# A change to a kernel

A Trainium2 kernel in Tile. Each change is traced through the code before it is run; then its result is given, and at the end why.

## The inputs

From the reference program:

~~~python
D_MODEL = 1024
BATCH = 1
SEQ = 512
DEPTH = 2
N_MIXERS = 2
HEAD_DIM = 64
ATTN_HEADS = D_MODEL // HEAD_DIM
ATTN_WIDTH = ATTN_HEADS * HEAD_DIM
DILATED_GROUPS = ((128, 1), (512, 4), (2048, 16))
N_GROUPS_A = len(DILATED_GROUPS)
ATTN_IN_COLS = 3 * N_GROUPS_A * ATTN_WIDTH + ATTN_WIDTH
REL_BUCKETS = 32
REL_MAX_DIST = 2048
SSM_WIDTH = D_MODEL
SSM_GROUP = 16
SSM_N_GROUPS = SSM_WIDTH // SSM_GROUP
SSM_STATE = 64
N_ATTN_LAYERS = (DEPTH + 1) // 2
N_SSM_LAYERS = DEPTH // 2
EPS = 1e-6
NEG = -1e30
DEPTH_2 = 4
N_MIXERS_2 = 3
N_A = (DEPTH_2 + 2) // N_MIXERS_2
N_B = (DEPTH_2 + 1) // N_MIXERS_2
N_C = DEPTH_2 // N_MIXERS_2
DA_HEADS = 8
DA_HEAD_DIM = 64
DA_QK = 2 * DA_HEADS * DA_HEAD_DIM
DA_V = DA_HEADS * 2 * DA_HEAD_DIM
HG_EXPAND = 128
HG_HEADS = D_MODEL // HG_EXPAND
HG_KDIM = HG_EXPAND
HG_VDIM = D_MODEL // HG_HEADS
HG_FDIM = HG_HEADS * HG_KDIM
HG_CHUNK = 64
SW_Q_HEADS = 16
SW_KV_HEADS = 2
SW_HEAD_DIM = 64
SW_GROUP = SW_Q_HEADS // SW_KV_HEADS
def setup_inputs(seed=0):
    out = dict(first_inputs(seed))
    for name, value in second_inputs(seed + 1).items():
        if name != "x":
            out[name + "_2"] = value
    return out
def setup_inputs(seed=0):
    import zlib
    import numpy as np
    out = dict(_drawn_inputs(seed))
    spreads = {}
    factors = {'ssm_a_re': 8.0,
     'ssm_b_glu': 8.0,
     'hg_lower_bound_2': 8.0,
     'da_subln_2': 8.0,
     'hg_gnorm_2': 8.0,
     'sw_sinks_2': 8.0}
    for name, (base, spread) in spreads.items():
        noise = np.random.default_rng([zlib.crc32(name.encode()), seed]).standard_normal(out[name].shape)
        drawn = base * np.exp(spread * noise) if base else spread * noise
        out[name] = jnp.asarray(drawn.astype(out[name].dtype))
    for name, factor in factors.items():
        out[name] = (out[name] * factor).astype(out[name].dtype)
    return out
~~~

## The kernel

This version passes the check below. Parts that the changes do not touch are left out, as marked.

~~~python
import math
from contextlib import ExitStack
from itertools import chain
import numpy as np
import concourse.bass as bass
import concourse.tile as tile
from concourse import mybir
from concourse._compat import with_exitstack
F32 = mybir.dt.float32
F32R = mybir.dt.float32r
ACTF = mybir.ActivationFunctionType
ALU = mybir.AluOpType
AX = mybir.AxisListType
P = 128
S = 512
D = 1024
TB = S // P
KT = D // P
ALPHA = 8.0 ** 0.25
BIG = 1e30
def run(steps):
    for _ in steps:
        pass
def together(active, n):
    for _ in range(n):
        for g in list(active):
            if next(g, active) is active:
                active.remove(g)
        yield
def weave(main, fill, n, of, after=0):
    i = j = 0
    for _ in main:
        i += 1
        while j < n and j * of < (i - after) * n:
            j += 1
            next(fill, None)
class Core:
    def __init__(self, ctx, tc):
        self.tc = tc
        nc = self.nc = tc.nc
        def pool(name, bufs, **k):
            return ctx.enter_context(tc.tile_pool(name=name, bufs=bufs, **k))
        PS = bass.MemoryType.PSUM
        self.const = pool("const", 1)
        self.wraw = pool("wraw", 2)
        self.whi = pool("whi", 3)
        self.wlo = pool("wlo", 3)
        self.t2p = pool("t2p", 8)
        self.gp = pool("gp", 16)
        self.pp = None
        self.sm = pool("sm", 4)
        self.dram = pool("dram", 1, space=bass.MemoryType.DRAM)
        self.ps_mm = pool("ps_mm", 3, space=PS)
        self.ps_sc = pool("ps_sc", 2, space=PS)
        self.ps_tr = pool("ps_tr", 2, space=PS)
        self.ps_av = pool("ps_av", 1, space=PS)
        self.n = 0
        ones = self.const.tile([P, P], F32, name="ones")
        self.ident = self.const.tile([P, P], F32, name="ident")
        nc.gpsimd.memset(ones, 1.0)
        nc.gpsimd.affine_select(out=self.ident, in_=ones, pattern=[[-1, P]], compare_op=ALU.is_equal,
                                fill=0.0, base=0, channel_multiplier=1)
        self.mhalf = self.const.tile([P, 4], F32, name="mhalf")
        nc.gpsimd.memset(self.mhalf, -0.5)
        self.xh = self.const.tile([P, KT, S], F32R, name="xh")
        self.xl = self.const.tile([P, KT, S], F32R, name="xl")
# ... lines 67 to 72 stand in the diff
    def close_tables(self):
        while self.bg is not None:
            self.tick()
        self.side.close()
        self.pp = self.side.enter_context(self.tc.tile_pool(name="pp", bufs=6, side="right"))
    def tb1(self, shape, name, bufs=1, tag=None):
        return self.tb.tile(shape, F32, tag=tag or name, name=self.nm(name), bufs=bufs)
    def tick(self):
        self.ticks += 1
        if self.bg is None or self.ticks <= 1:
            return
        if next(self.bg, True):
            self.bg = None
    def nm(self, s):
        self.n += 1
        return f"{s}_{self.n}"
    def g(self, shape, dt=F32, name="g", pool=None):
        return (pool or self.gp).tile(shape, dt, tag="g", name=self.nm(name))
    def t2(self, shape, dt=F32, name="t"):
        return self.t2p.tile(shape, dt, tag="t2", name=self.nm(name))
    def small(self, shape, name, bufs=None):
        return self.sm.tile(shape, F32, tag=name, name=self.nm(name), bufs=bufs)
    def psum(self, shape, pool, name="ps"):
        return pool.tile(shape, F32, tag="ps", name=self.nm(name))
    def bcast(self, vec, name="bc"):
        t = self.g([P, vec.shape[0]], name=name, pool=self.pp)
        self.nc.sync.dma_start(out=t, in_=vec.partition_broadcast(P))
        return t
    def split(self, src, hi, lo):
# ... lines 102 to 107 stand in the diff
            n = w.shape[1]
            self.nc.sync.dma_start(out=raw[:, :, c:c + n], in_=w.rearrange("(k p) c -> p k c", p=P))
            c += n
        hi = self.whi.tile([P, kt, cols], F32R, tag="w", name=self.nm("wh"))
        lo = self.wlo.tile([P, kt, cols], F32R, tag="w", name=self.nm("wl"))
        self.split(raw, hi, lo)
        return hi, lo
    def mm3(self, ps, a, b, start, stop):
        nc = self.nc
        nc.tensor.matmul(ps, lhsT=a[0], rhs=b[0], start=start, stop=False)
        nc.tensor.matmul(ps, lhsT=a[0], rhs=b[1], start=False, stop=False)
        nc.tensor.matmul(ps, lhsT=a[1], rhs=b[0], start=False, stop=stop)
    def xT(self, k, sl):
        return self.xh[:, k, sl], self.xl[:, k, sl]
    def projF(self, *a, **k):
        run(self.projF_steps(*a, **k))
    def projF_steps(self, pieces, cols, epi, X=None):
        X = X or self.xT
        wh, wl = self.chunk(pieces, KT, cols)
        for m in range(cols // P):
            ps = self.psum([P, S], self.ps_mm, "mm")
            ms = slice(m * P, m * P + P)
            for k in range(KT):
                self.mm3(ps, (wh[:, k, ms], wl[:, k, ms]), X(k, slice(0, S)), k == 0, k == KT - 1)
                if k == KT // 2 - 1:
                    yield
            epi(m, ps)
            yield
    def projF_halves(self, *a, **k):
        run(self.projF_halves_steps(*a, **k))
    def projF_halves_steps(self, ws, epis):
        ch = [self.chunk(w if isinstance(w, list) else [w], KT, 256) for w in ws]
        pss = [[self.psum([P, S], pool, "mm") for m in range(2)] for pool in (self.ps_sc, self.ps_mm)]
        for hf in range(2):
            ts = slice(hf * 256, hf * 256 + 256)
            for c in range(2):
                for m in range(2):
                    ms = slice(m * P, m * P + P)
                    for k in range(KT):
                        self.mm3(pss[c][m][:, ts], (ch[c][0][:, k, ms], ch[c][1][:, k, ms]), self.xT(k, ts),
                                 k == 0, k == KT - 1)
                    if hf == 1:
                        epis[c](m, pss[c][m])
                    yield
    def projT(self, *a):
        run(self.projT_steps(*a))
    def projT_steps(self, w, epi):
        toks = [slice(i * P, i * P + P) for i in range(TB)]
        wh, wl = self.chunk([w], KT, 256)
        for tp in range(2):
            ps = self.psum([P, 2, 256], self.ps_mm, "mm")
            for j in range(2):
                for k in range(KT):
                    self.mm3(ps[:, j, :], self.xT(k, toks[2 * tp + j]), (wh[:, k, :], wl[:, k, :]),
                             k == 0, k == KT - 1)
                if j == 0:
                    yield
            epi(tp, ps)
            yield
    def down(self, *a, **k):
        run(self.down_steps(*a, **k))
    def down_steps(self, X, w, epi):
        ch = [self.chunk([w[:, n * 512:n * 512 + 512]], 4, 512) for n in range(2)]
        for tb in range(TB):
            for n in range(2):
                ps = self.psum([P, 512], self.ps_mm, "mm")
                for k in range(4):
                    self.mm3(ps, X(k, slice(tb * P, tb * P + P)), (ch[n][0][:, k, :], ch[n][1][:, k, :]),
                             k == 0, k == 3)
                epi(tb, n, ps)
                yield
# ... lines 179 to 191 left out
    def sigmoid(self, out, x):
        A = self.nc.scalar.activation
        A(out=out, in_=x, func=ACTF.Exp, scale=-1.0)
        A(out=out, in_=out, func=ACTF.Ln, bias=1.0)
# ... lines 196 to 204 left out
    def moments(self, x):
        st = self.small([P, 2, 6], "bnst")
        mv = self.small([P, 2], "bnmv")
        for c in range(2):
            self.nc.vector.bn_stats(out=st[:, c, :], in_=x[:, c * 512:(c + 1) * 512])
        self.nc.vector.bn_aggr(out=mv, in_=st)
# ... lines 211 to 214 left out
    def rms_rstd(self, x, ms=None):
        if ms is None:
# ... lines 217 to 231 left out
    def residual(self, tb, n, ps, first):
        sl = slice(n * 512, n * 512 + 512)
        h = self.h[tb]
        if first:
# ... lines 236 to 239 left out
    def out_proj(self, G, w, ln_g, ln_b):
        yield from self.down_steps(G, w[0:512], lambda tb, n, ps: self.residual(tb, n, ps, True))
        gb, bb = self.bcast(ln_g, "lng"), self.bcast(ln_b, "lnb")
        def epi(tb, n, ps):
# ... lines 244 to 247 left out
        yield from self.down_steps(lambda k, ts: G(4 + k, ts), w[512:], epi)
    def ffn(self, w_up, w_down, ln_g, ln_b, p, w_ple):
        nc = self.nc
        us = {}
        def up(st):
            us[st] = []
            def epi(m, ps):
                if m == 0:
                    us[st].append((self.g([P, 2, S], F32R, "uh"), self.g([P, 2, S], F32R, "ul")))
# ... lines 257 to 260 left out
                self.split(u, us[st][-1][0][:, m, :], us[st][-1][1][:, m, :])
            ws = [w_up[:, st * 512 + c * 256:st * 512 + c * 256 + 256] for c in range(2)]
            if st == 0:
                self.projF_halves(ws, [epi, epi])
            else:
                for w in ws:
                    self.projF([w], 256, epi)
        def down(st, done=None):
            def epi(tb, n, ps):
                self.residual(tb, n, ps, st == 0)
                if done and n == 1:
                    done(tb)
            self.down(lambda k, ts: (us[st][k // 2][0][:, k % 2, ts], us[st][k // 2][1][:, k % 2, ts]),
                      w_down[st * 512:st * 512 + 512], epi)
            del us[st]
        up(0)
        for st in range(1, 8):
            up(st)
            down(st - 1)
        pp = self.ple_prepare(p)
# ... lines 281 to 300 left out
    def ple_product(self, ph, pl, w_ple):
        wh, wl = self.chunk([w_ple], 2, 1024)
        e = [self.g([P, D], name="ple") for _ in range(TB)]
        for tb in range(TB):
            ts = slice(tb * P, tb * P + P)
            for n in range(2):
                ns = slice(n * 512, n * 512 + 512)
                ps = self.psum([P, 512], self.ps_sc, "mm")
                for k in range(2):
                    self.mm3(ps, (ph[:, k, ts], pl[:, k, ts]), (wh[:, k, ns], wl[:, k, ns]), k == 0, k == 1)
                self.nc.scalar.copy(e[tb][:, ns], ps)
        return e
    def ple(self, e, w_gate, last, out=None):
        nc = self.nc
        for c in range(4):
            cs = slice(c * 256, c * 256 + 256)
            def epi(tp, ps):
# ... lines 318 to 327 left out
            self.projT(w_gate[:, cs], epi)
    def bias_operands(self, rel_bias, onehot, L):
# ... lines 330 to 332 left out
        nc.scalar.dma_start(out=rb[0:32, :], in_=rel_bias)
# ... lines 334 to 353 left out
    def pair_scores(self, products, bias, lo, nm, l, seed):
        nc = self.nc
        ps = self.psum([P, 2, 256], self.ps_sc, "sc")
        s = self.t2([P, 2, 256], name="s")
        for e in range(2):
            products(e, ps[:, e, :])
            nc.vector.tensor_tensor_reduce(out=s[:, e, lo:], in0=ps[:, e, :256 - lo], in1=bias[:, e, lo:], scale=1.0,
                                           scalar=seed[:, e:e + 1] if seed is not None else 3e38,
                                           op0=ALU.add, op1=ALU.min, accum_out=nm[:, e:e + 1])
            nc.scalar.activation(out=s[:, e, lo:], in_=s[:, e, lo:], func=ACTF.Exp, scale=-1.0,
                                 bias=nm[:, e:e + 1], accum_out=l[:, e:e + 1])
        return s
    def pair_turn(self, s, lo, copy):
        ps = self.psum([P, 2, 2, P], self.ps_tr, "tr")
# ... lines 368 to 386 left out
    def dilated(self, w_in, d1, g_out, rest):
        nc = self.nc
        def col(which, g, q):
            c0 = which * 3072 + g * 1024 + q * 256
            return w_in[:, c0:c0 + 256]
# ... lines 392 to 396 left out
        def project_v(qd, g, t):
            t["v", g] = V = self.g([P, TB, 256], name="v")
            if g == 0:
                yield from self.projT_steps(col(2, 0, qd),
                                            lambda tp, ps: nc.scalar.copy(V[:, 2 * tp:2 * tp + 2, :], ps))
                return
            def epi(m, ps):
# ... lines 404 to 411 left out
            yield from self.projF_steps([col(2, g, qd)], 256, epi)
        def with_late(steps):
            while True:
                n = len(late)
                if next(steps, steps) is steps:
# ... lines 417 to 421 left out
        def project_q(qd, g, t):
# ... lines 423 to 426 left out
            def epi(m, ps):
# ... lines 428 to 430 left out
            yield from self.projF_steps([col(0, g, qd)], 256, epi)
        def project_k(qd, g, t):
            t["k", g] = K = self.g([P, 2, S], name="k")
            yield from self.projF_steps([col(1, g, qd)], 256,
                                        lambda m, ps: nc.vector.tensor_copy(dst(K, m, g), view(ps, g)))
        def project_z(qd, t):
            t["z"] = zs = self.g([P, 2, S], name="zs")
            yield from self.projF_steps([w_in[:, 9216 + qd * 256:9472 + qd * 256]], 256,
                                        lambda m, ps: self.silu(zs[:, m, :], ps))
        def bias(qd, t):
            t["b0"] = self.g([P, 4, 256], name="b0")
            self.bias_tile(t["b0"], d1, 4 * qd, 4, 127, 256)
        def attend(qd, g, t):
            st = t["st", g] = self.small([P, TB, 2, 4], f"st{g}", 2)
# ... lines 445 to 449 left out
            def scores(i):
                u, m = divmod(i, 2)
                us, hs = slice(u * P, u * P + P), slice(2 * m, 2 * m + 2)
                def products(e, ps):
                    if g == 0:
                        k0 = max(0, u - 1) * P
                        nc.tensor.matmul(ps[:, :u * P + P - k0], lhsT=t["q", 0][m][:, e, us],
                                         rhs=t["k", 0][:, m, k0:u * P + P], start=True, stop=True)
                        return
                    for i in range(2):
                        nc.tensor.matmul(ps[:, i * P:i * P + P], lhsT=t["q", 1 + i][m][:, e, us],
                                         rhs=t["k", 1 + i][:, m, us], start=True, stop=True)
                return self.pair_scores(products, b[:, hs, :], lo(i), st[:, u, 0, hs], st[:, u, 1, hs], None)
# ... lines 463 to 480 left out
        def merge(qd, t):
            st0, st1, O0, O1, zs = t["st", 0], t["st", 1], t["O", 0], t["O", 1], t["z"]
# ... lines 483 to 486 left out
            for i, (st, other, O) in enumerate(sides):
# ... lines 488 to 498 left out
            for x8, (st, other, O) in zip(x8s, sides):
# ... lines 500 to 504 left out
                nc.vector.tensor_tensor(out=mn, in0=st[:, :, 0, :], in1=po[:, :, 0, :], op=ALU.min)
                nc.vector.tensor_tensor(out=e[:, 0], in0=mn, in1=st[:, :, 0, :], op=ALU.subtract)
                nc.vector.tensor_tensor(out=e[:, 1], in0=mn, in1=po[:, :, 0, :], op=ALU.subtract)
                nc.scalar.activation(out=e, in_=e, func=ACTF.Exp)
                den = self.small([P, TB, 4], "den", 2)
                nc.vector.tensor_tensor(out=den, in0=e[:, 1], in1=po[:, :, 1, :], op=ALU.mult)
                nc.vector.tensor_tensor(out=mn, in0=e[:, 0], in1=st[:, :, 1, :], op=ALU.mult)
                nc.vector.tensor_tensor(out=den, in0=den, in1=mn, op=ALU.add)
                nc.vector.reciprocal(out=den, in_=den)
                nc.vector.tensor_tensor(out=den, in0=den, in1=e[:, 0], op=ALU.mult)
                Ov = O.rearrange("p u (h d) -> p (u h) d", d=64)
                nc.vector.tensor_tensor(out=Ov, in0=Ov,
                                        in1=den.rearrange("p u (h o) -> p (u h) o", o=1).to_broadcast([P, 16, 64]),
                                        op=ALU.mult)
            yield
            for m in range(2):
                ms = slice(m * P, m * P + P)
                p0 = self.psum([P, TB, P], self.ps_tr, "tr")
                p1 = self.psum([P, TB, P], self.ps_tr, "tr")
                for u in range(TB):
                    self.trans(p0[:, u, :], O0[:, u, ms])
                for u in range(TB):
                    self.trans(p1[:, u, :], O1[:, u, ms])
                t = self.t2([P, S])
                nc.scalar.copy(t, p0.rearrange("p u t -> p (u t)"))
                tv = t.rearrange("p (j r) -> p r j", r=4)
                nc.vector.tensor_tensor(out=tv, in0=tv, in1=p1, op=ALU.add)
                nc.vector.tensor_tensor(out=t, in0=t, in1=zs[:, m, :], op=ALU.mult)
                self.split(t, hi[:, m, :], lo[:, m, :])
                yield
        now = {}
        bias(0, now)
        for f in (project_v, project_q, project_k):
            run(f(0, 0, now))
        for qd in range(4):
            nxt = {}
            fill = with_late(chain(*(f(qd, g, now) for g in (1, 2) for f in (project_v, project_q, project_k))))
            weave(attend(qd, 0, now), fill, 24, 9)
            run(fill)
            for n in "qkv":
                del now[n, 0]
            if qd < 3:
                fill = chain(project_z(qd, now), project_v(qd + 1, 0, nxt), project_q(qd + 1, 0, nxt))
                weave(attend(qd, 1, now), fill, 12, 10)
                run(fill)
                bias(qd + 1, nxt)
                fill = project_k(qd + 1, 0, nxt)
                weave(merge(qd, now), fill, 4, 4)
                run(fill)
                now = nxt
        self.close_tables()
# ... lines 556 to 562 stand in the diff
        for tb in range(TB):
            rs = self.rms_rstd(self.h[tb])
            nc.vector.scalar_tensor_tensor(out=self.h[tb], in0=self.h[tb], scalar=rs, in1=gb,
                                           op0=ALU.mult, op1=ALU.mult)
# ... lines 567 to 573 stand in the diff
        self.h = [self.g([P, D], name="h", pool=pool) for _ in range(TB)]
        for tb in range(TB):
            queue.dma_start(out=self.h[tb], in_=x[tb * P:tb * P + P])
# ... lines 577 to 583 stand in the diff
        for st in range(2):
            if st == 1:
                gb = self.bcast(post_g)
                nb = self.bcast(next_g) if next_g is not None else None
                self.load_h(x, nc.gpsimd, pool=self.pp if nb is None else None)
            def epi(tb, n, ps):
                sl = slice(n * 512, n * 512 + 512)
                if st == 0:
                    nc.scalar.copy(y[tb][:, sl], ps)
                    return
                nc.vector.tensor_tensor(out=y[tb][:, sl], in0=y[tb][:, sl], in1=ps, op=ALU.add)
                if n == 0:
                    ms[tb] = self.small([P, 2], "ms")
                self.mean_sq(y[tb][:, sl], ms[tb][:, n:n + 1])
                if n == 0:
                    return
                rs = self.rms_rstd(y[tb], ms[tb])
                h = self.h[tb]
                nc.vector.scalar_tensor_tensor(out=y[tb], in0=y[tb], scalar=rs, in1=gb, op0=ALU.mult, op1=ALU.mult)
                nc.vector.tensor_tensor(out=h, in0=h, in1=y[tb], op=ALU.add)
                if nb is None:
                    self.to_x(h, tb)
                    return
                if spill is not None:
                    nc.gpsimd.dma_start(out=spill[tb * P:tb * P + P], in_=h)
# ... lines 609 to 615 stand in the diff
        nc.gpsimd.dma_start(out=lt, in_=lam.partition_broadcast(P))
        lam2 = self.small([P, 2], "lam2", 1)
        junk = self.t2([P, 2, 64], name="lj")
        for i in range(2):
            nc.vector.tensor_tensor_reduce(out=junk[:, i, :], in0=lt[:, 2 * i, :], in1=lt[:, 2 * i + 1, :], scale=1.0,
                                           scalar=0.0, op0=ALU.mult, op1=ALU.add, accum_out=lam2[:, i:i + 1])
        nc.scalar.activation(out=lam2, in_=lam2, func=ACTF.Exp)
        nlam = self.small([P, 1], "nlam", 1)
        nc.vector.tensor_tensor(out=nlam, in0=lam2[:, 1:2], in1=lam2[:, 0:1], op=ALU.subtract)
        nc.vector.tensor_scalar(out=nlam, in0=nlam, scalar1=-lam_init, scalar2=None, op0=ALU.add)
        sub = self.small([P, 128], "sub", 1)
        nc.gpsimd.dma_start(out=sub, in_=subln.partition_broadcast(P))
        nc.vector.tensor_scalar(out=sub, in0=sub, scalar1=1.0 - lam_init, scalar2=None, op0=ALU.mult)
        def project(qd, out):
            cs = lambda i, n: w_in[:, i * 1024 + qd * 256 + n.start:i * 1024 + qd * 256 + n.stop]
            V = self.g([P, TB, 256], name="v")
            yield from self.projT_steps(cs(2, slice(0, 256)),
                                        lambda tp, ps: nc.scalar.copy(V[:, 2 * tp:2 * tp + 2, :], ps))
            for m in range(2):
                bt = self.g([P, 2, S], name="bt")
                self.bias_tile(bt, d2, 4 * qd + 2 * m, 2, 127, S)
                q, kh, kl = (self.g([P, 2, S], F32R, n) for n in ("q", "kh", "kl"))
                epi = lambda i, ps: (self.pack_k(ps, kh, kl) if i else self.pack_q(ps, q))
                ms = slice(m * P, m * P + P)
                yield from self.projF_steps([cs(0, ms), cs(1, ms)], 256, epi)
                out.append((bt, q, kh, kl, V))
        def scores(bt, Q, Kh, Kl, V, u, m):
            nk = u * P + P
            nm, l = self.small([P, 2], "nm"), self.small([P, 2], "l")
            ss = []
            for e in range(2):
                ps = self.psum([P, S], self.ps_sc, "sc")
                s = self.t2([P, S], name="s")
                self.packed_scores(ps[:, :max(nk, 256)], Q[:, e, u * P:nk], Kh[:, e, :], Kl[:, e, :],
                                   slice(0, max(nk, 256)))
                nc.vector.tensor_tensor_reduce(out=s[:, :nk], in0=ps[:, :nk], in1=bt[:, e, S - nk:], scale=1.0,
                                               scalar=3e38, op0=ALU.add, op1=ALU.min, accum_out=nm[:, e:e + 1])
                nc.scalar.activation(out=s[:, :nk], in_=s[:, :nk], func=ACTF.Exp, scale=-1.0,
                                     bias=nm[:, e:e + 1], accum_out=l[:, e:e + 1])
                ss.append(s)
            r1, f2 = self.small([P, 2], "r1"), self.small([P, 1], "f2")
            nc.vector.reciprocal(out=r1, in_=l)
            nc.vector.tensor_tensor(out=f2, in0=l[:, 0:1], in1=r1[:, 1:2], op=ALU.mult)
            nc.vector.tensor_tensor(out=f2, in0=f2, in1=nlam, op=ALU.mult)
            a = ss[0]
            nc.vector.scalar_tensor_tensor(out=a[:, :nk], in0=ss[1][:, :nk], scalar=f2, in1=a[:, :nk],
                                           op0=ALU.mult, op1=ALU.add)
# ... lines 663 to 680 left out
        def attend(qd, qkv):
            late, ots = {}, {}
            for i in range(8 + 3):
# ... lines 684 to 694 left out
                if i >= 4 and i % 2 == 0:
                    m, w = divmod(i // 2 - 2, 2)
                    ts = slice(256 * w, 256 * w + 256)
                    self.put(ots.pop(i // 2 - 2), *(g[:, m, ts] for g in g_out[qd]))
                yield
        self.heads_by_quarters(project, attend, rest, 14, 11, 0, 1)
    def put(self, ot, hi, lo):
        ps = self.psum([P, 2, P], self.ps_tr, "tr")
# ... lines 703 to 721 left out
        self.nc.tensor.matmul(ps, lhsT=q, rhs=kh[:, ks], start=True, stop=False)
        self.nc.tensor.matmul(ps, lhsT=q, rhs=kl[:, ks], start=False, stop=True)
    def heads_by_quarters(self, project, attend, rest, n, period, tail, after):
        qkv, active = [], []
        run(project(0, qkv))
        for qd in range(4):
            nxt = []
            fill = project(qd + 1, nxt) if qd < 3 else rest
# ... lines 730 to 734 left out
            run(fill)
            qkv = nxt
    def swa(self, w_in, sinks, d2, g_out, rest):
# ... lines 738 to 750 left out
        k0, k1 = w_in[:, 1024:1088], w_in[:, 1088:1152]
        def project(qd, out):
# ... lines 753 to 755 left out
            w, q_epi = [w_in[:, qd * 256:qd * 256 + 256]], lambda m, ps: self.pack_q(ps, Q[m])
            if qd:
                yield from self.projF_steps(w, 256, q_epi)
            else:
                yield from self.projF_halves_steps([[k0, k0, k1, k1], w], [
                    lambda m, ps: self.split(ps, Kh[:, m, :], Kl[:, m, :]), q_epi])
                yield from self.projF_steps([w_in[:, 1152:1280]], 128, v_epi)
            out += b0, Q
        def attend(qd, bq):
# ... lines 765 to 787 left out
            def values(i, pt):
# ... lines 789 to 796 left out
                if m == 1:
                    us = slice(u * P, u * P + P)
                    self.split(po.pop(u), g_out[qd][0][:, :, us], g_out[qd][1][:, :, us])
            return self.attend_pairs(8, scores, lo, values)
        self.heads_by_quarters(project, attend, rest, 20, 10, 0, 0)
    def pairs(self):
        return [(self.g([P, 2, S], F32R, "gh"), self.g([P, 2, S], F32R, "gl")) for _ in range(4)]
    def of_pairs(self, G):
        return lambda k, ts: (G[k // 2][0][:, k % 2, ts], G[k // 2][1][:, k % 2, ts])
# ... lines 806 to 809 left out
        ps = self.psum([P, 4, 8], self.ps_av, "lb")
# ... lines 811 to 814 left out
        mx, sm = t[:, 0, :], t[:, 1, :]
# ... lines 816 to 827 left out
    def hgrn(self, w_in, gnorm, lower, masks, g_out, rest):
# ... lines 829 to 838 left out
        def project(qd, out):
            cs = lambda i: w_in[:, i * 1024 + qd * 256:i * 1024 + qd * 256 + 256]
            q, k, G, V = (self.g([P, 2, S], name=n) for n in "qkGv")
            sg = self.g([P, 2, S], name="sg", pool=self.pp)
            V = V.rearrange("p a (u c) -> p (a u) c", c=256)
            def f_epi(m, ps):
                h = 2 * qd + m
                f = G[:, m, :]
# ... lines 847 to 853 left out
            if qd:
                yield from self.projF_steps([cs(1)], 256, f_epi)
                yield from self.projF_steps([cs(0)], 256, q_epi)
            else:
                yield from self.projF_halves_steps([cs(1), cs(0)], [f_epi, q_epi])
            yield from self.projT_steps(cs(2), lambda tp, ps: nc.scalar.copy(V[:, 2 * tp:2 * tp + 2, :], ps))
            yield from self.projF_steps([cs(3)], 256, lambda m, ps: self.silu(sg[:, m, :], ps))
            out += q, k, G, V, sg
        def attend(qd, t):
            q, k, G, V, sg = t
            heads = [self.hgrn_head(q[:, m, :], k[:, m, :], G[:, m, :], V[:, :, m * P:m * P + P], sg[:, m, :], gn, mk,
                                    g_out[qd][0][:, m, :], g_out[qd][1][:, m, :]) for m in range(2)]
            for i in range(16):
                next(heads[0], None)
                if i >= 6:
                    next(heads[1], None)
                yield
        self.heads_by_quarters(project, attend, rest, 16, 13, 3, 4)
    def hgrn_head(self, q, k, G, V, sg, gn, mk, out_h, out_l):
        nc = self.nc
        A = self.t2([P, TB, P], name="A")
        Gt = G.rearrange("p (u t) -> p u t", t=P)
        cut = lambda a, h: a.rearrange("p (b t) -> p b t", t=2 * h)
        def prepare(i):
            h = 64 >> i
            U = self.t2([P, S], name="U")
            Gv, Uv = cut(G, h), cut(U, h)
# ... lines 881 to 899 left out
        ps = self.psum([P, TB, P], self.ps_sc, "lv")
        for u in range(TB):
            us = slice(u * P, u * P + P)
            nc.tensor.matmul(ps[:, u, :], lhsT=k[:, us], rhs=q[:, us], start=True, stop=True)
        nc.vector.tensor_tensor(out=A, in0=ps, in1=self.ident[:, None, :].to_broadcast([P, TB, P]), op=ALU.mult)
        yield
        for i in range(1, 7):
# ... lines 907 to 923 left out
            if i == 3:
                ps = self.psum([P, 3, P], self.ps_av, "st")
# ... lines 926 to 933 left out
        Q, o, t = G, q, k
        nc.scalar.activation(out=Q, in_=G, func=ACTF.Exp)
# ... lines 936 to 952 left out
        ps = self.psum([P, TB, P], self.ps_tr, "tr")
# ... lines 954 to 970 left out
    def s5_tables(self, T, a_re, a_im, log_dt, b_re, b_im, c_re, c_im, d_skip):
        nc = self.nc
        V = nc.vector
        NG, NA, W = 64, 9, 7
        T.update({n: self.dram.tile(s, F32, name="s5" + n) for n, s in (
            ("mi", [8, P, 8, P]), ("mo", [8, P, 8, P]), ("w", [8, P, 8, P]), ("ct", [8, P, S]), ("st", [8, P, S]))})
        def sc(name, n=NG):
            return self.tb1([P, n], name)
        are, aim, dt, x = sc("are"), sc("aim"), sc("dt"), sc("ax")
# ... lines 980 to 1134 left out
        def rotations(ft, hf):
            ws = slice(8 * ft + 4 * hf, 8 * ft + 4 * hf + 4)
            ct, st, t = (self.tb1([P, 4, 64], "w", W) for _ in range(3))
            V.memset(ct[:, :, 0:1], 1.0)
            V.memset(st[:, :, 0:1], 0.0)
            for j in range(6):
                n = 1 << j
                ab = [v[:, 3 + j, ws].rearrange("p (g o) -> p g o", o=1).to_broadcast([P, 4, n]) for v in (AC, AS)]
                self.cmul(ct[:, :, n:2 * n], st[:, :, n:2 * n], ct[:, :, 0:n], st[:, :, 0:n], ab[0], ab[1],
                          t[:, :, 0:n])
            V.tensor_scalar(out=st, in0=st, scalar1=nsgn, scalar2=None, op0=ALU.mult)
            for n, v in (("ct", ct), ("st", st)):
                nc.sync.dma_start(out=T[n][ft][:, 256 * hf:256 * hf + 256], in_=v.rearrange("p g k -> p (g k)"))
        loaded = load(0)
        yield
        for ft in range(8):
            cg, cw, bb, bbs, bx = prepare(ft, *loaded)
            if ft < 7:
                loaded = load(ft + 1)
            cks = []
            for hf in range(4):
                ck, bt = pair(ft, hf, cg, cw, bb, bbs)
                cks.append(ck)
                yield
                turned(ft, hf, bt)
                if hf % 2:
                    within(ft, hf // 2, bx, cks[-2:])
            rotations(ft, 0)
            rotations(ft, 1)
            yield
    def s5(self, w_in, w_glu, b_glu, T):
        nc = self.nc
        V = nc.vector
        bg = self.small([P, 8], "bg", 1)
        nc.gpsimd.dma_start(out=bg, in_=b_glu.rearrange("(f p) -> p f", p=P))
        ud = self.dram.tile([8, P, 8, 64], F32, name="s5u")
        yd = self.dram.tile([8, P, 8, 64], F32, name="s5y")
        G, zs, par_a, par_b, uf, yts = {}, {}, {}, {}, {}, {}
        fl = lambda t: t.rearrange("p g k -> p (g k)")
        by_chunk = lambda d: d.rearrange("(g c) s k -> (c s) g k", c=16)
        def load_a(ft):
            mi, cs = self.g([P, 8, P], name="mi"), self.g([P, 2, 8, 64], name="cs")
            nc.sync.dma_start(out=mi, in_=T["mi"][ft])
            for i, n in enumerate(("ct", "st")):
                nc.sync.dma_start(out=fl(cs[:, i]), in_=T[n][ft])
            par_a[ft] = mi, cs[:, 0], cs[:, 1]
        def load_b(ft):
            w, mo = (self.g([P, 8, P], name=n, pool=self.pp) for n in ("w", "mo"))
            nc.sync.dma_start(out=w, in_=T["w"][ft])
            nc.sync.dma_start(out=mo, in_=T["mo"][ft])
            par_b[ft] = w, mo
        def turn_w(ft):
            w, mo = par_b[ft]
            wt = self.g([P, 8, 16, 8], name="wt", pool=self.pp)
            nc.gpsimd.tensor_copy(wt.rearrange("p g c s -> p g s c"), w.rearrange("p g (s c) -> p g s c", c=16))
            par_b[ft] = wt.rearrange("p g c s -> p g (c s)"), mo
# ... lines 1191 to 1197 stand in the diff
            nc.scalar.copy(out[0:64], in_[64:128])
            nc.scalar.copy(out[64:128], in_[0:64])
        def states(ft):
            mi, ct, st = par_a.pop(ft)
            u, f = uf[ft][:, 0], uf[ft][:, 1]
            rt = self.t2([P, 8, 64], name="rt")
            nc.gpsimd.tensor_copy(rt, T["r8"][:, 8 * ft:8 * ft + 8].rearrange("p (g o) -> p g o", o=1)
                                  .to_broadcast([P, 8, 64]))
            nc.gpsimd.memset(rt[:, :, 0:1], 0.0)
            pf = self.psum([P, 8, 64], self.ps_sc, "f")
            for g in range(8):
                nc.tensor.matmul(pf[:, g, :], lhsT=mi[:, g, :], rhs=u[:, g, :], start=True, stop=True)
            fs = self.t2([P, 8, 64], name="fs")
            swapped(fs, pf)
            V.tensor_tensor(out=f, in0=pf, in1=ct, op=ALU.mult)
            V.tensor_tensor(out=fs, in0=fs, in1=st, op=ALU.mult)
            V.tensor_tensor(out=f, in0=f, in1=fs, op=ALU.add)
            V.tensor_tensor_scan(out=fl(f), data0=fl(rt), data1=fl(f), initial=0.0, op0=ALU.mult, op1=ALU.add)
            fs = self.t2([P, 8, 64], name="fs")
            swapped(fs, f)
            V.tensor_tensor(out=f, in0=f, in1=ct, op=ALU.mult)
            V.tensor_tensor(out=fs, in0=fs, in1=st, op=ALU.mult)
            V.tensor_tensor(out=f, in0=f, in1=fs, op=ALU.subtract)
        def outputs(ft):
            w, mo = par_b.pop(ft)
            t = uf.pop(ft)
            py = self.psum([P, 8, 64], self.ps_sc, "y")
            for g in range(8):
                nc.tensor.matmul(py[:, g, :], lhsT=w[:, g, :], rhs=t[:, 0, g, :], start=True, stop=False)
# ... lines 1227 to 1235 stand in the diff
            yt = fl(yts.pop(ft))
            nc.scalar.activation(out=yt, in_=yt, func=ACTF.Gelu_apprx_tanh)
            self.split(yt, *(t[:, ft % 2, :] for t in G[ft // 2]))
        def gate(z, ps):
            if z % 2 == 0:
                zs[z // 2] = self.g([P, 2, S], name="zs")
# ... lines 1242 to 1250 stand in the diff
                    if slots[ft] == n:
                        f(ft)
        def slot(n, ps):
            if tiles[n] < 8:
                store_u(tiles[n], ps)
# ... lines 1256 to 1264 stand in the diff
            sg = self.t2([P, S], name="sg")
            nc.scalar.activation(out=sg, in_=ps, func=ACTF.Sigmoid, bias=bg[:, ft:ft + 1])
            y = self.t2([P, S], name="y")
            gh, gl = (t[:, ft % 2, :].bitcast(F32) for t in G[ft // 2])
            V.tensor_tensor(out=y, in0=gh, in1=gl, op=ALU.add)
            V.tensor_tensor(out=y, in0=y, in1=sg, op=ALU.mult)
            V.tensor_tensor(out=sg.rearrange("p (k s) -> p s k", s=8), in0=y.rearrange("p (s k) -> p s k", k=64),
                            in1=zs[ft // 2][:, ft % 2, :].rearrange("p (s k) -> p s k", k=64), op=ALU.mult)
            self.split(sg, self.xh[:, ft, :], self.xl[:, ft, :])
        for c in range(4):
            self.projF([w_glu[:, c * 256:c * 256 + 256]], 256, lambda m, ps: glu(2 * c + m, ps), X=self.of_pairs(G))
def level_masks():
    out = np.zeros((128, 7, 64), np.float32)
    for i in range(7):
        h = 64 >> i
        for s in range(128):
            if s % (2 * h) < h:
                b = s // (2 * h)
                out[s, i, b * h:b * h + h] = 1
    return out
def buckets(dist, max_dist):
    n = np.maximum(dist, 1).astype(np.float32)
    large = 16 + (np.log(n / np.float32(16)) / np.float32(math.log(max_dist / 16)) * np.float32(16)).astype(np.int32)
    return np.where(dist < 16, np.maximum(dist, 0), np.minimum(large, 31))
def onehot(dist, valid, max_dist):
    o = np.zeros((33, len(dist)), np.float32)
    b = buckets(dist, max_dist)
    for i in range(len(dist)):
        if valid[i]:
            o[b[i], i] = -1.0
        else:
            o[32, i] = BIG
    return o
def constants():
    i = np.arange(384)
    j = 127 - np.arange(256)
    oh1 = np.concatenate([
        onehot(255 - i, (i >= 127) & (i <= 255), 2048),
        onehot(4 * j, j >= 0, 2048),
        onehot(4 * j, (j >= 0) & (j % 4 == 0), 2048)], axis=1)
    r = 511 - np.arange(640)
    w = 255 - i
    oh2 = np.concatenate([onehot(r, r >= 0, 128), onehot(w, (w >= 0) & (w < 128), 128)], axis=1)
    return {"oh1": oh1, "oh2": oh2, "lmask": level_masks()}
@with_exitstack
def blocks(ctx: ExitStack, tc: tile.TileContext, a: dict, out: bass.AP):
    c = Core(ctx, tc)
    c.exp_ln_tables()
    c.open_tables()
    ctx.callback(lambda: c.side.close())
    T = {}
    c.bg = c.s5_tables(T, *[a["ssm_" + n][0] for n in (
# ... lines 1317 to 1323 stand in the diff
    for i in range(4):
        G = c.pairs()
        j = i // 3
        kind = ("da", "hg", "sw")[i % 3]
        rest = c.out_proj(c.of_pairs(G), a[f"{kind}_w_out_2"][j], a["ln_g_2"][i, 0], a["ln_b_2"][i, 0])
        if i % 3 == 0:
            c.diff_attention(a["da_w_in_2"][j], a["da_lambda_2"][j], a["da_subln_2"][j], d2,
                             0.8 - 0.6 * math.exp(-0.3 * i), G, rest)
        elif i % 3 == 1:
            c.hgrn(a["hg_w_in_2"][j], a["hg_gnorm_2"][j], a["hg_lower_bound_2"], a["lmask"], G, rest)
        else:
            c.swa(a["sw_w_in_2"][j], a["sw_sinks_2"][j], d2, G, rest)
        run(rest)
        e = c.ffn(a["w_up_2"][i], a["w_down_2"][i], a["ln_g_2"][i, 1], a["ln_b_2"][i, 1],
                  a["p_2"][i, 0], a["w_ple_2"][i])
        c.ple(e, a["w_ple_gate_2"][i], i == 3, out[0])
_INS = ["x", "rel_bias", "attn_pre_norm", "attn_w_in", "attn_w_out", "attn_post_norm", "ssm_pre_norm", "ssm_w_in",
        "ssm_a_re", "ssm_a_im", "ssm_log_dt", "ssm_b_re", "ssm_b_im", "ssm_c_re", "ssm_c_im", "ssm_d", "ssm_w_glu",
        "ssm_b_glu", "ssm_w_out", "ssm_post_norm", "p_2", "rel_bias_2", "hg_lower_bound_2", "da_w_in_2",
        "da_lambda_2", "da_subln_2", "da_w_out_2", "hg_w_in_2", "hg_gnorm_2", "hg_w_out_2", "sw_w_in_2",
        "sw_sinks_2", "sw_w_out_2", "ln_g_2", "ln_b_2", "w_up_2", "w_down_2", "w_ple_2", "w_ple_gate_2"]
def kernel(**inputs):
    import concourse.bacc as _bacc
    from concourse.bass_utils import run_bass_kernel_spmd as _run
    nc = _bacc.Bacc("TRN2", target_bir_lowering=False, num_devices=1)
    arrays, aps = {}, {}
    for name, a in [(n, inputs[n]) for n in _INS] + list(constants().items()):
        a = np.ascontiguousarray(a)
        arrays[f"in_{name}_dram"] = a
        aps[name] = nc.dram_tensor(f"in_{name}_dram", a.shape, mybir.dt.from_np(a.dtype), kind="ExternalInput").ap()
    out = nc.dram_tensor("out_0_dram", (1, S, D), F32, kind="ExternalOutput").ap()
    with tile.TileContext(nc) as tc:
        blocks(tc, aps, out)
    r = _run(nc, [arrays], core_ids=[0])
    return r.results[0]["out_0_dram"]
~~~

## The check

Each version is built for the chip and then run in the instruction-level simulator with its race detector on. The run must end, and the outputs must be finite and agree with the reference within bounds. A version can fail by a data race, a semaphore race, a deadlock, NaN or inf, wrong values, a read of memory that it has not written, or a refusal by the build. The simulator fills memory that was never written with NaN and refuses most reads of bytes that still belong to an earlier tile. Tile gives a tile its slot at its first write; tiles of one tag take their slots in the order in which the code first writes them, while other ready work may be reordered; a deadlock over slots is found when the kernel is built.

## Change 1, to the kernel above

~~~diff
--- before.py
+++ after.py
@@ -67,6 +67,7 @@
         self.h = None
         self.bg = None
         self.ticks = 0
+        self.ahead = None
     def open_tables(self):
         self.side = ExitStack()
         self.tb = self.side.enter_context(self.tc.tile_pool(name="tb", bufs=1, side="right"))
@@ -102,6 +103,9 @@
         self.nc.scalar.copy(hi, src)
         self.nc.vector.tensor_tensor(out=lo, in0=src, in1=hi.bitcast(F32), op=ALU.subtract)
     def chunk(self, pieces, kt, cols):
+        if self.ahead is not None:
+            ready, self.ahead = self.ahead, None
+            return ready
         raw = self.wraw.tile([P, kt, cols], F32, tag="w", name=self.nm("wr"))
         c = 0
         for w in pieces:
@@ -556,7 +560,7 @@
         fill = chain(project_z(3, now), rest)
         weave(attend(3, 1, now), fill, 8, 10)
         weave(merge(3, now), fill, 4, 4)
-    def mixer_a(self, x, pre_g, post_g, w_in, w_out, bias, next_g, spill=None):
+    def mixer_a(self, x, pre_g, post_g, w_in, w_out, bias, next_g, spill=None, next_w=None):
         nc = self.nc
         bias = self.bias_operands(*bias)
         gb = self.load_h(x, nc.sync, pre_g)
@@ -567,7 +571,8 @@
             self.to_x(self.h[tb], tb)
         d1 = self.bias_vectors(*bias)
         G = []
-        rest = self.out_proj_rms(lambda k, ts: self.of_pairs(G)(k, ts), w_out, post_g, x, next_g, spill)
+        rest = self.out_proj_rms(lambda k, ts: self.of_pairs(G)(k, ts), w_out, post_g, x, next_g, spill,
+                                 next_w)
         self.dilated(w_in, d1, G, rest)
         run(rest)
     def load_h(self, x, queue, gain=None, pool=None):
@@ -577,7 +582,7 @@
             if tb == 0 and gain is not None:
                 gain = self.bcast(gain)
         return gain
-    def out_proj_rms(self, G, w, post_g, x, next_g, spill=None):
+    def out_proj_rms(self, G, w, post_g, x, next_g, spill=None, next_w=None):
         nc = self.nc
         y = [self.g([P, D], name="y", pool=self.pp if spill is not None else None) for _ in range(TB)]
         ms = {}
@@ -609,7 +614,12 @@
                 rs = self.rms_rstd(h)
                 nc.vector.scalar_tensor_tensor(out=y[tb], in0=h, scalar=rs, in1=nb, op0=ALU.mult, op1=ALU.mult)
                 self.to_x(y[tb], tb)
-            yield from self.down_steps(lambda k, ts: G(4 * st + k, ts), w[st * 512:st * 512 + 512], epi)
+            steps = self.down_steps(lambda k, ts: G(4 * st + k, ts), w[st * 512:st * 512 + 512], epi)
+            if st == 1 and next_w is not None:
+                next(steps)
+                self.ahead = self.chunk([next_w], KT, 256)
+                yield
+            yield from steps
     def diff_attention(self, w_in, lam, subln, d2, lam_init, g_out, rest):
         nc = self.nc
         lt = self.t2([P, 4, 64], name="lam")
@@ -1191,7 +1201,7 @@
         def store_u(ft, ps):
             us = self.t2([P, 8, 64], name="us")
             nc.scalar.copy(us[:, ::-1, :], ps.rearrange("p (k s) -> p s k", s=8))
-            nc.gpsimd.dma_start(out=ud[ft], in_=us)
+            nc.scalar.dma_start(out=ud[ft], in_=us)
             uf[ft] = t = self.g([P, 2, 8, 64], name="uf")
             nc.gpsimd.dma_start(out=t[:, 0], in_=by_chunk(ud[ft]))
         def swapped(out, in_):
@@ -1227,9 +1237,9 @@
                 nc.tensor.matmul(py[:, g, 1:64], lhsT=mo[:, g, :], rhs=t[:, 1, g, 0:63], start=False, stop=True)
             ys = self.t2([P, 8, 64], name="ys")
             nc.scalar.copy(ys, py)
-            nc.gpsimd.dma_start(out=by_chunk(yd[ft]), in_=ys)
+            nc.scalar.dma_start(out=by_chunk(yd[ft]), in_=ys)
             yts[ft] = yt = self.t2([P, 8, 64], name="yt")
-            nc.gpsimd.dma_start(out=yt, in_=yd[ft])
+            nc.sync.dma_start(out=yt, in_=yd[ft])
         def gelu(ft):
             if ft % 2 == 0:
                 G[ft // 2] = self.g([P, 2, S], F32R, "gh"), self.g([P, 2, S], F32R, "gl")
@@ -1242,9 +1252,9 @@
             nc.scalar.activation(out=zs[z // 2][:, z % 2, :].rearrange("p (s k) -> p s k", k=64),
                                  in_=ps.rearrange("p (k s) -> p s k", s=8), func=ACTF.Silu)
         tiles = 0, 1, 8, 9, 2, 3, 4, 5, 6, 7, 10, 11, 12, 13, 14, 15
-        stages = ((states, (3, 4, 6, 7, 8, 9, 10, 12)), (outputs, (5, 6, 8, 9, 10, 11, 12, 14)),
-                  (gelu, (8, 8, 11, 11, 13, 13, 15, 15)), (turn_w, (4, 5, 7, 8, 9, 10, 11, 13)),
-                  (load_a, (-1, -1, -1, 3, 4, 6, 7, 8)), (load_b, (2, 3, 5, 6, 8, 9, 10, 11)))
+        stages = ((states, (4, 5, 6, 7, 8, 9, 10, 11)), (outputs, (6, 7, 8, 9, 10, 11, 12, 13)),
+                  (gelu, (9, 9, 11, 11, 13, 13, 15, 15)), (turn_w, (5, 6, 7, 8, 9, 10, 11, 12)),
+                  (load_a, (-1, -1, -1, 4, 5, 6, 7, 8)), (load_b, (2, 3, 5, 6, 7, 8, 9, 10)))
         def stage_work(n):
             for f, slots in stages:
                 for ft in range(8):
@@ -1256,9 +1266,11 @@
             else:
                 gate(tiles[n] - 8, ps)
             stage_work(n)
+        wc = [w_in[:, c * P:c * P + 256] for c in tiles[::2]]
+        first = self.projF_halves_steps(wc[:2], [lambda m, ps: slot(m, ps), lambda m, ps: slot(2 + m, ps)])
+        next(first)
         stage_work(-1)
-        wc = [w_in[:, c * P:c * P + 256] for c in tiles[::2]]
-        self.projF_halves(wc[:2], [lambda m, ps: slot(m, ps), lambda m, ps: slot(2 + m, ps)])
+        run(first)
         for c in range(2, 8):
             self.projF([wc[c]], 256, lambda m, ps: slot(2 * c + m, ps))
         def glu(ft, ps):
@@ -1317,7 +1329,7 @@
         "a_re", "a_im", "log_dt", "b_re", "b_im", "c_re", "c_im", "d")])
     x1 = c.dram.tile([S, D], F32, name="x1")
     c.mixer_a(a["x"][0], a["attn_pre_norm"][0], a["attn_post_norm"][0], a["attn_w_in"][0], a["attn_w_out"][0],
-              (a["rel_bias"], a["oh1"], 896), a["ssm_pre_norm"][0], x1)
+              (a["rel_bias"], a["oh1"], 896), a["ssm_pre_norm"][0], x1, a["ssm_w_in"][0][:, 0:256])
     c.s5(a["ssm_w_in"][0], a["ssm_w_glu"][0], a["ssm_b_glu"][0], T)
     d2 = c.bias_vectors(*c.bias_operands(a["rel_bias_2"], a["oh2"], 1024))
     run(c.out_proj_rms(c.xT, a["ssm_w_out"][0], a["ssm_post_norm"][0], x1, None))
~~~

### Trace

1. Hunks in order.
 - `Core`: new field `self.ahead = None`.
 - `chunk`: returns and clears `self.ahead` when it is set.
 - `mixer_a` and `out_proj_rms`: pass `next_w` along. At `st == 1` the first down step is taken, then `self.chunk([next_w], KT, 256)` fills one slot each of `wraw` (2), `whi` (3) and `wlo` (3).
 - `store_u`: the store to `ud[ft]` moves from the gpsimd queue to the scalar queue.
 - `outputs`: the store to `yd[ft]` moves to scalar, the load of `yt` to sync.
 - `stages`: new slot numbers, touching `gp` (16), `pp` (6), `t2p` (8) and `ps_sc` (2).
 - `first`: the generator is advanced one step before `stage_work(-1)`.
 - `blocks`: passes `a["ssm_w_in"][0][:, 0:256]`.

2. Can the stored chunk reach the wrong consumer? `down_steps` evaluates `ch = [self.chunk(...) for n in range(2)]` before its first yield, so `next(steps)` makes both down chunks while `ahead` is None. The assignment then makes a real chunk. The remaining seven steps of `down_steps` call no `chunk`. `merge` contains none, and `project_z(3, now)` precedes `rest` in the chain, so it is exhausted before. In `s5`, `load_a`, `load_b` and the `bg` load call none. The next call is the first element of `ch` in `projF_halves_steps`.

3. Is it the same weight? `tiles[::2]` is 0, 8, 2, 4, 6, 10, 12, 14, so `wc[0] = w_in[:, 0:256]`, with KT and 256 columns. That is exactly `next_w`, and the return is the pair `hi, lo`. `wc[1]`, columns 1024 to 1279, goes through the normal path since `ahead` is None again. The second `out_proj_rms` call leaves `next_w` None.

4. Do the generators keep their count? At `st == 1` the yields are one after the prefetch plus seven from `yield from steps`: eight, as before. The lambda over `st` is consumed inside its own iteration. The positional call to `mixer_a` ends `next_g, x1, next_w`, matching the signature.

5. Weight slots. Call the st 0 chunks e0, e1 and the st 1 chunks d0, d1. d0 takes the third `whi` slot, d1 waits for e0's last matmul, and the prefetch A waits for e1's. All those matmuls precede in code. `wc[1]` then needs d0 or d1, released by down matmuls that need nothing from A. `wraw` needs only d0's split to finish. Sizes are 8 x 256 x 4 = 8192 bytes, equal to 4 x 512 x 4, so the tag does not grow. No cycle.

6. PSUM across the new `first`. `next(first)` makes the chunks, names two `ps_sc` and two `ps_mm` tiles, and runs 24 matmuls for hf 0, c 0, m 0. No epilogue runs. `stage_work(-1)` only runs `load_a` for 0, 1, 2, which is DMA. `run(first)` gives slots 0, 1 (c 0) and 2, 3 (c 1). The earliest `states` is now slot 4, after both `ps_sc` tiles have been read by `store_u` at slots 0 and 1. Accumulation order within each tile is unchanged.

7. Availability of every dictionary entry. `uf` is set at slots 0, 1, 4, 5, 6, 7, 8, 9 for ft 0 to 7.
 - `states` at 4..11: ft 2 at 6 after 4; ft 7 at 11 after 9.
 - `load_a` at -1, -1, -1, 4..8: ft 3 at 4 before states at 7; ft 7 at 8 before 11.
 - `load_b` at 2, 3, 5..10; `turn_w` at 5..12: ft 0 2 before 5, ft 2 5 before 7, ft 7 10 before 12.
 - `outputs` at 6..13: each one slot after its `turn_w` and two after its `states`.
 - `gelu` at 9, 9, 11, 11, 13, 13, 15, 15: outputs at 6, 7; 8, 9; 10, 11; 12, 13. At slot 9 `outputs(3)` runs before `gelu`, and gelu takes ft 0 and 1. G pairs are created at even ft first.
 No read precedes its producer.

8. Does `pp` with 6 slots overflow? Slot 2: w0, mo0 (2). Slot 3: 4. Slot 5: `turn_w(0)` makes wt0 (5), the copy frees w0 (4), `load_b(2)` makes 6: mo0, wt0, w1, mo1, w2, mo2. Slot 6: `outputs(0)` frees wt0, mo0 (4), wt1 (5), w1 freed (4), `load_b(3)` 6. The pattern repeats to slot 10 with w7, mo7. It is exactly full, but every wait is on an `outputs` or `turn_w` earlier in code. The y tiles and `gb`, `nb` from the mixer also fill six, and their last readers precede s5.

9. `gp` with 16 slots. Six from the first loads; uf0, uf1, zs0 make 9 by slot 2. Slot 4: uf2 10, states(0) frees mi and cs 8, `load_a(3)` 10. Slot 5: 11, 9, 11. Slot 6: uf4 12, states 10, outputs 9, load 11. Slots 7 and 8 repeat. Slot 9: uf7 12, states 10, outputs 9, G0 11. Slot 10: zs1 12, then 10, then 9. Slot 11: 7, 6, then a G pair 8. Slots 12 to 15 end at 12. The peak is 12.

10. `t2p` with 8. The long-lived tiles are `yt`: yt0..yt3 stand at slot 9 before `gelu` pops two, and yt2..yt5 at 11. That is four, plus transient `us`, `rt`, `fs`, `ys`. rt and both `fs` die inside `states`; `us` and `ys` die when their stores finish. A `yt` release hangs on `gelu`, which needs `yt` and a `gp` pair. Could a `gp` pair in turn wait on t2? Step 9 leaves four spare, so not for want of a `gp` slot.

11. The moved queues. The write `ud[ft]` on scalar is read by `by_chunk(ud[ft])` on gpsimd; `yd[ft]` is written on scalar and read on sync. The Trainium skill's DMA page says that even one queue does not order a write before a read; only the completion semaphore does. So the old placement gave no order to lose. `ud` and `yd` are tiles of the `dram` pool, and the framework tracks read-after-write through tile access history and emits the semaphores whatever the queue. Each ft has its own row, so no rewrite follows.

12. Legality on those queues. All operands are F32, with no cast, accumulate or transpose, so the hardware generators on ACT and SP accept them. `(c s)` merges because c steps 512 and s steps 64. The 128 x 8 runs of 256 bytes are about 1024 descriptors over 16 engines, far below 65,535. `us` is SBUF, fully written by the reversed copy; `ys` is fully written by the copy of `py`.

13. Can in-order queues block for ever? On sync, `yt` waits for the `yd` store, which waits for `ys` from matmuls; `load_b` at slot 6 waits for `outputs(0)`'s matmuls, not for `yt0`. On scalar each store follows the copy that fills it. Neither waits on something queued behind it.

14. Forecast. The riskiest access is the reuse of `ahead`, closed by `ready, self.ahead = self.ahead, None` together with `wc[0]` being columns 0 to 255. Next is the exactly full `pp`, closed by `outputs` popping `par_b` before the next `load_b`. The DRAM round trips rest on tile tracking of the `dram` pool. No fault is found; a pass is expected.

Verdict before the run: it passes the check (chance of passing: 89 in 100).

### Result

The version passed the check. It also gave the right result on a Trainium2 chip.

## Why change 1 passed

A near version deadlocked:

~~~text
DeadlockException: Deadlock detected!
Tile sub_3977_25097 (needed by I-25098, InstDMACopy from kernel.py::637) is waiting for a slot of tag 'sub' of pool 'sm' (bufs=1); all of that tag's slots are held by sub_1505_8959.
Tile wt_1268_7554 (needed by I-7555, InstTensorCopy from kernel.py::1199) is waiting for a slot of tag 'g' of pool 'pp' (bufs=6); all of that tag's slots are held by mo_1244_7397, mo_1246_7426, mo_1260_7496, w_1243_7396, w_1245_7425, w_1259_7495.
Tile mm_1338_7930 (needed by I-7931, InstMatmult from kernel.py::121) is waiting for a slot of tag 'ps' of pool 'ps_mm' (bufs=3); all of that tag's slots are held by mm_1287_7651, mm_1305_7745, mm_1320_7833.
[cut]
~~~

From that version to this one:

~~~diff
--- before.py
+++ after.py
@@ -1255,5 +1255,5 @@
         stages = ((states, (4, 5, 6, 7, 8, 9, 10, 11)), (outputs, (6, 7, 8, 9, 10, 11, 12, 13)),
                   (gelu, (9, 9, 11, 11, 13, 13, 15, 15)), (turn_w, (5, 6, 7, 8, 9, 10, 11, 12)),
-                  (load_a, (-1, -1, -1, 4, 5, 6, 7, 8)), (load_b, (2, 3, 4, 7, 8, 9, 10, 11)))
+                  (load_a, (-1, -1, -1, 4, 5, 6, 7, 8)), (load_b, (2, 3, 5, 6, 7, 8, 9, 10)))
         def stage_work(n):
             for f, slots in stages:
~~~

The tightest place is pool `pp`, with six slots. `load_b` takes two per `ft` (`w`, `mo`). `turn_w` takes a third, `wt`, and only its copy lets `w` go.

The near version had `load_b` at `(2, 3, 4, 7, ...)`. After slot 4 three pairs fill all six slots. At slot 5 `turn_w(0)` needs a slot for `wt`, but the first `w` is released only by the copy that writes `wt`, and the first `mo` only by `outputs(0)`, which comes later and itself needs `wt`. The message names this pair: `wt_1268_7554`, needed by `InstTensorCopy`, waits while three `w` and three `mo` hold all of `pp`. The blocked `mm` and `sub` tiles are likely consequences.

Here `load_b(2)` stands at slot 5, and `stages` lists `turn_w` before `load_b`, so within that slot the order is `wt0` (five held), `w0` freed (four), then the third pair (six). At slot 6 `outputs(0)` frees `wt0` and `mo0` before `turn_w(1)` and `load_b(3)`, and the count returns to six. The rule comes from the code and the message: a tile whose release needs a later tile of the same pool and tag must leave that later tile a slot, either free or freed by work that does not need it.

The trace in hindsight. Step 8 decided it: it counted `pp` to exactly six at slots 5 and 6 and put `turn_w(0)` ahead of `load_b(2)`, which is the order the near version broke. Step 14 names only part of what closes `pp`: at slot 5 no `outputs` has run yet, and it is the copy of `turn_w(0)` that frees `w0` for `load_b(2)`, as step 8 counts. Recounted: 12 of 16 in `gp`, at most four standing `yt` tiles, eight yields at `st == 1`, and 24 matmuls in the first half step all agree. Step 2 says of `merge` "contains none", though part of `merge` is left out. The result settles the open points: reuse of `ahead`, tracking of the DRAM round trips across queues, and the `t2p` order all held in the check, and the chip run gave the right result.

To carry over. When loads are moved earlier in a staged schedule, recount the pool slot by slot in the order of the stage list, and check that a step which needs a new tile before it can free an old one of the same tag still finds a slot.
